# A change to a kernel

A Trainium2 kernel in raw Bass. Each change is traced through the code before it is run; then its result is given, and at the end why.

## The inputs

From the reference program:

~~~python
D_MODEL = 1024
BATCH = 1
SEQ = 128
DEPTH = 2
DEC_BATCH = 1
DEC_SEQ = 256
PAST_LEN = 128
GRID_W = 64
N_HEAD_A = 4
HD_A = 64
DV_A = 2 * HD_A
WIDTH_A = N_HEAD_A * DV_A
N_HEAD_B = 4
DK_B = 128
DV_B = 128
WIDTH_B = N_HEAD_B * DV_B
N_HEAD_C = 8
N_KV_C = 2
HD_C = 64
WIDTH_C = N_HEAD_C * HD_C
N_BRANCH = 3
D_FF = 2816
CHUNK = 64
Q_BLOCK = 128
ROPE_THETA = 10000.0
EPS = 1e-6
COL_SIZES = (
    N_HEAD_A * 2 * HD_A, N_HEAD_A * 2 * HD_A, WIDTH_A,
    N_HEAD_B * DK_B, WIDTH_B, N_HEAD_B * DK_B, N_HEAD_B * DK_B, WIDTH_B,
    WIDTH_C, N_KV_C * HD_C, N_KV_C * HD_C,
    N_BRANCH * D_MODEL,
)
COL_SPLITS = tuple(int(s) for s in np.cumsum(COL_SIZES)[:-1])
D_IN = int(sum(COL_SIZES))
kernel_name = 'hybrid_diffusion_prefix_trunk_step'
_drawn_inputs = setup_inputs
def setup_inputs(seed: int = 0) -> dict:
    key = jax.random.key(seed)
    ks = jax.random.split(key, 32)
    nrm = jax.random.normal
    f32 = jnp.float32
    d = D_MODEL
    return {
        'x_prompt': nrm(ks[0], (BATCH, SEQ, d), f32),
        'x_sample': nrm(ks[1], (DEC_BATCH, DEC_SEQ, d), f32),
        'c': nrm(ks[2], (DEC_BATCH, d), f32),
        'cache_a_k': nrm(ks[3], (DEC_BATCH, DEPTH, PAST_LEN, N_HEAD_A, 2 * HD_A), f32),
        'cache_a_v': nrm(ks[4], (DEC_BATCH, DEPTH, PAST_LEN, N_HEAD_A, DV_A), f32),
        'state_hgrn': nrm(ks[5], (DEC_BATCH, DEPTH, 2, N_HEAD_B, DK_B, DV_B), f32),
        'cache_c_k': nrm(ks[6], (DEC_BATCH, DEPTH, PAST_LEN, N_KV_C, HD_C), f32),
        'cache_c_v': nrm(ks[7], (DEC_BATCH, DEPTH, PAST_LEN, N_KV_C, HD_C), f32),
        'c_ctx': nrm(ks[8], (d,), f32),
        'ada_w': nrm(ks[9], (DEPTH, d, 9 * d), f32) * d ** -0.5,
        'ada_b': 0.02 * nrm(ks[10], (DEPTH, 9 * d), f32),
        'norm_pre': 1.0 + 0.05 * nrm(ks[11], (DEPTH, 3, d), f32),
        'norm_post': 1.0 + 0.05 * nrm(ks[12], (DEPTH, 3, d), f32),
        'ffn_gate': nrm(ks[13], (DEPTH, 2, d, D_FF), f32) * d ** -0.5,
        'ffn_up': nrm(ks[14], (DEPTH, 2, d, D_FF), f32) * d ** -0.5,
        'ffn_down': nrm(ks[15], (DEPTH, 2, D_FF, d), f32) * D_FF ** -0.5,
        'w_in': nrm(ks[16], (DEPTH, d, D_IN), f32) * d ** -0.5,
        'diff_lambda': 0.1 * nrm(ks[17], (DEPTH, 4, HD_A), f32),
        'diff_subln': 1.0 + 0.05 * nrm(ks[18], (DEPTH, DV_A), f32),
        'hgrn_lb': 0.5 * nrm(ks[19], (2, DEPTH, N_HEAD_B * DK_B), f32),
        'hgrn_gnorm': 1.0 + 0.05 * nrm(ks[20], (DEPTH, DV_B), f32),
        'gqa_qnorm': 1.0 + 0.05 * nrm(ks[21], (DEPTH, HD_C), f32),
        'gqa_knorm': 1.0 + 0.05 * nrm(ks[22], (DEPTH, HD_C), f32),
        'w_branch_a': nrm(ks[23], (DEPTH, WIDTH_A, d), f32) * WIDTH_A ** -0.5,
        'w_branch_b': nrm(ks[24], (DEPTH, WIDTH_B, d), f32) * WIDTH_B ** -0.5,
        'w_branch_c': nrm(ks[25], (DEPTH, WIDTH_C, d), f32) * WIDTH_C ** -0.5,
        'w_out': nrm(ks[26], (DEPTH, d, d), f32) * d ** -0.5,
    }
def setup_inputs(seed=0):
    import zlib
    import numpy as np
    out = dict(_drawn_inputs(seed))
    spreads = {}
    factors = {'state_hgrn': 8.0, 'gqa_qnorm': 8.0}
    for name, (base, spread) in spreads.items():
        noise = np.random.default_rng([zlib.crc32(name.encode()), seed]).standard_normal(out[name].shape)
        drawn = base * np.exp(spread * noise) if base else spread * noise
        out[name] = __import__('jax').numpy.asarray(drawn.astype(out[name].dtype))
    for name, factor in factors.items():
        out[name] = (out[name] * factor).astype(out[name].dtype)
    return out
~~~

## The kernel

This version passes the check below. Parts that the changes do not touch are left out, as marked.

~~~python
from collections import namedtuple
from contextlib import ExitStack
import math
import numpy as np
import concourse.bass as bass
from concourse import mybir
D, SEQ, LAT, DEPTH, PAST = 1024, 128, 256, 2, 128
T = SEQ + LAT
NB = T // 128
KT = D // 128
FF = 2816
FT = FF // 128
HA, HB, HC, KVC = 4, 4, 8, 2
GRID_W = 64
EPS = 1e-6
THETA = 10000.0
# ... lines 17 to 30 stand in the diff
        self.n = {}
    def start(self, key, value):
        self.n[key] = value
    def next(self, key, count=1):
        self.n[key] = self.n.get(key, 0) + count
        return self.n[key]
    def value(self, key, back=0):
        return self.n.get(key, 0) - back
def build(nc, io, out):
# ... lines 40 to 44 left out
    def at(name, shape, dt, offset):
        size = (int(np.prod(shape[1:])) * (1 if dt == u8 else 4) + 31) // 32 * 32
        return nc.alloc_sbuf_tensor_at(name, shape, dt, offset=offset), offset + size
    x, o = at("x", [128, KT, T], f32, base)
    hold, _ = at("hold", [128, 6, 1024], f32, o)
    h_hi, o = at("h_hi", [128, KT, T], f32r, o)
    h_lo, o = at("h_lo", [128, KT, T], f32r, o)
    raw, o = at("raw", [128, RAW, 1024], f32, o)
    w_hi, o = at("w_hi", [128, SPLIT, 1024], f32r, o)
    w_lo, o = at("w_lo", [128, SPLIT, 1024], f32r, o)
    R = o
    act_hi, o = at("act_hi", [128, FT, T], f32r, R)
    act_lo, R_END = at("act_lo", [128, FT, T], f32r, o)
    x_out, _ = at("x_out", [128, NB, D], f32, R)
    proj, r = at("proj", [128, P_TILES, T], f32, R)
    s_in, r = at("s_in", [128, 2, HB, 128], f32, r)
    s_mid, r = at("s_mid", [128, 2, HB, 128], f32, r)
# ... lines 62 to 67 stand in the diff
    gates = in_proj("gates", AQ, 4, f32)
    gate_b = in_proj("gate_b", AK, 8, f32)
    S_IN = R + P_TILES * T * 4
# ... lines 71 to 80 left out
    hold_sq, _ = at("hold_sq", [128, 3, 1024], f32, o - KT * T * 4)
    silu, o = at("silu", [128, 2, T], f32, o)
    prod, o = at("prod", [128, 2, T], f32, o)
    Y_END = Y + 36864
# ... lines 85 to 91 stand in the diff
    first_w, o = at("first_w", [128, 16, 1024], f32, R)
    lam_in, o = at("lam_in", [128, DEPTH, 4, 64], f32, o)
    lam_p, o = at("lam_p", [128, DEPTH * 2, 64], f32, o)
    mask_f, o = at("mask_f", [128, 2, len(LEVELS), 64], f32, o)
    assert o <= R_END
# ... lines 97 to 135 left out
    k_sum, _ = at("k_sum", [128, HB * T], f32, W1)
    scan_b, _ = at("scan_b", [128, HB * T], f32, S_IN)
# ... lines 138 to 149 left out
    con, o = at("con", [128, C_N], f32, o)
# ... lines 151 to 155 left out
    mod, o = at("mod", [128, MOD_TILES, 2], f32, o)
    tick, o = at("tick", [128, 1], f32, o)
    tick_a, o = at("tick_a", [128, 1], f32, o)
    c_col, o = at("c_col", [128, KT, 32], f32, o)
# ... lines 160 to 179 left out
    head_ones, swap = con[:, C_HEAD:C_HEAD + 128], con[:, C_SWAP:C_SWAP + 128]
    with ExitStack() as ctx:
        def pb(name, shape):
            return ctx.enter_context(nc.psum_tensor(name, shape, f32))
        X = [pb("X0", [128, 2, 512]), pb("X1", [128, 2, 512])]
# ... lines 185 to 190 stand in the diff
        hi_ready = [sem(f"hi_ready{s}") for s in range(SPLIT)]
        lo_ready = [sem(f"lo_ready{s}") for s in range(SPLIT)]
        first_in = [sem(f"first_in{n}") for n in range(16)]
        unit_done = [sem(f"unit_done{s}") for s in range(SPLIT)]
        x_free = [sem("x0_free"), sem("x1_free")]
# ... lines 196 to 202 stand in the diff
                 "c_sq_ready c_sum_ready c_root_ready c_norm_done dup_ready dup_copied "
# ... lines 204 to 206 left out
        S = {n: sem(n) for n in names}
# ... lines 208 to 212 left out
        def weight(w, L, r0, nk, col, width, f=None):
            v = w[ds(L, 1), r0:r0 + nk * 128, ds(col, width)] if f is None else \
                w[ds(L, 1), f, r0:r0 + nk * 128, ds(col, width)]
            return v.rearrange("l (k p) c -> p (l k) c", p=128)
        def halves(L, w, col, dest, rhs, tag, tiles=KT, f=None):
# ... lines 218 to 226 stand in the diff
            return Unit("w", 4, 256, weight(io[f"w_branch_{'abc'[b]}"], L, 0, 4, i * 256, 256), 0, 0, True, True, ("br", b),
                        (f"y{'abc'[b]}", i), 0, 0, 0, 0, 0)
        def between(units, riders, first=0, rest=0):
            out_, n, r = units[:first], len(units) - first - rest, len(riders)
            for j, u in enumerate(units[first:]):
                out_.append(u)
                out_ += riders[j * r // n:(j + 1) * r // n]
            return out_
        def paired(units):
            return [units[0], units[2], units[1], units[3], *units[4:]]
        def up_units(L, f):
            u = []
            for i in range(11):
                u += halves(L, "ffn_gate", i * 256, 0, "h", ("gate", i), f=f) + halves(L, "ffn_up", i * 256, 1, "h", ("up", i), f=f)
            return u
        def down_units(L, f):
            u = []
            for j in range(4):
                u += halves(L, "ffn_down", j * 256, j % 2, "act", ("y", j), FT, f)
            return u
# ... lines 247 to 264 left out
            return u
# ... lines 266 to 285 stand in the diff
        for name, units in PHASES.items():
            for j, u in enumerate(units):
                if u.kind == "w":
                    u = u._replace(n=len(W), split=len(W) % SPLIT, split_turn=len(W) // SPLIT)
                else:
                    u = u._replace(n=len(ALL) - len(W), raw=-1)
                if name[1] in ("fill", "merge"):
                    u = u._replace(dest=tiles)
                    for m in range(u.width // 128):
                        TILE_OF[name[0], u.tag[0], u.tag[1] * (u.width // 128) + m] = tiles + m
                        bank = (tiles + m) % 2 if name[1] == "fill" and j < AFTER_C else (tiles + m) % 4
                        BANK.append(bank)
                        TURN.append(turns[bank])
                        turns[bank] += 1
                    tiles += u.width // 128
                units[j] = u
                ALL.append((name, j))
# ... lines 303 to 352 stand in the diff
        @block.sync
        def _(sp):
            seen = Seen()
# ... lines 356 to 362 stand in the diff
                        if before.kind == "w":
                            sp.wait_ge(lo_ready[before.split], before.split_turn + 1)
                        else:
                            sp.wait_ge(S["ada_used"], before.n + 1)
                    sp.dma_start(raw_of(u).rearrange("p (k c) -> p k c", c=u.width), u.src).then_inc(loaded[u.raw], 16)
            sp.dma_start(con[:, 0:C_DUP], io["consts"][:, 0:C_DUP]).then_inc(S["const_in"], 16)
            sp.dma_start(rows[0:V_ROWS, 0:DEPTH, :], io["vec_rows"].rearrange("l r c -> r l c")).then_inc(S["rows_in"], 16)
            for name, r0, n, c0, w in (("c_ctx", M_CTX, KT, 0, 128), ("c", M_C, KT, 0, 128), ("hgrn_lb", M_LB, 16, 0, 128),
# ... lines 371 to 373 left out
                sp.dma_start(rows[r0:r0 + n, 2, c0:c0 + w], io[name]).then_inc(S["rows_in"], 16)
            sp.dma_start(x_rows[:, 0, :], io["x_prompt"][0]).then_inc(S["x_in"], 16)
            sp.dma_start(x_rows[:, 1:3, :], io["x_sample"][0].rearrange("(b p) c -> p b c", p=128)).then_inc(S["xs_in"], 16)
            for n, u in enumerate(PHASES["first"]):
                if n == 12:
                    stream(0, 2)
                sp.dma_start(raw_of(u).rearrange("p (k c) -> p k c", c=u.width), u.src).then_inc(first_in[u.n], 16)
            stream(2, RAW)
            sp.dma_start(con[:, C_DUP:], io["consts"][:, C_DUP:]).then_inc(S["table_in"], 16)
            sp.dma_start(lam_in[:, :, :, :], io["diff_lambda"].partition_broadcast(128)).then_inc(S["lam_in_s"], 16)
            sp.dma_start(mask_f[:, :, :, :], io["masks"]).then_inc(S["mask_in"], 16)
# ... lines 385 to 389 left out
        def _(pool):
# ... lines 391 to 430 left out
        def _(pe):
# ... lines 432 to 446 left out
            def gemm(u):
                pe.wait_ge(lo_ready[u.split], u.split_turn + 1)
                for m in range(u.width // 128):
# ... lines 450 to 453 left out
                    if m == 0 and u.width == 256:
                        mm.then_inc(S["half_done"], 1)
# ... lines 456 to 464 left out
            def ada_unit(u):
                if u.raw < 0:
# ... lines 467 to 511 stand in the diff
                    n += 1
                    pe.wait_ge(lo_ready[u.split], u.split_turn + 1)
                    if u.first:
                        pe.wait_ge(x_free[u.dest], seen.next(("xf", u.dest)))
# ... lines 516 to 522 stand in the diff
                        pe.wait_ge(lo_ready[u.split], u.split_turn + 1)
                        if u.first:
                            pe.wait_ge(x_free[u.dest], seen.next(("xf", u.dest)))
                    for m in range(2):
                        mm = product(X[u.dest][:, m, 0:T], u, m, u.k0, k == 0, k == KT - 1, (k % 4,))
# ... lines 528 to 532 left out
                    part(head[1], k)
# ... lines 534 to 550 stand in the diff
                nc.tensor.matmul(S5[:, 0:T], ones, y_sum[:, :], start=True, stop=False)
# ... lines 552 to 554 left out
            def x_sums(units):
                for k in range(KT):
# ... lines 557 to 563 stand in the diff
                for h in range(4):
# ... lines 565 to 577 left out
            def attention(kind):
# ... lines 579 to 595 left out
                def turn(n):
# ... lines 597 to 635 left out
            def recurrence():
                evicted("p", CQ - 1)
                turn_tokens(BI, [(0, X[0][:, 0, :]), (1, X[0][:, 1, :]), (2, X[1][:, 0, :])]).then_inc(S["nat_ready"], 1)
                pe.wait_ge(S["out_taken"], seen.value("out_taken"))
# ... lines 640 to 663 left out
                pe.wait_ge(S["lev_taken"], seen.value("lev_taken"))
# ... lines 665 to 692 left out
            def pairs_of_act():
                last = seen.next("act_ready", 11)
                return ("act_ready", *[min(last, last - 11 + 2 * n + 2) for n in range(6)])
# ... lines 696 to 702 stand in the diff
                pe.wait_ge(S["ctx_in"], seen.next("ctx_in", 32))
                for h in range(HA):
                    mm = nc.tensor.transpose(S6[:, h * 128:h * 128 + 128], ctx_k[:, h * 128:h * 128 + 128], ident)
# ... lines 706 to 731 left out
                nc.tensor.transpose(S6[:, 0:128], ctx_ck[:, :], ident).then_inc(S["nat_ready"], 1)
# ... lines 733 to 758 left out
            for b in range(NB):
# ... lines 760 to 763 left out
                for k in range(KT):
                    bank = (S7, S5)[k // 4][:, :] if b == 2 else X[b][:, k // 4, :]
                    mm = nc.tensor.transpose(bank[:, k % 4 * 128:k % 4 * 128 + 128],
                                             x_rows[:, b, k * 128:k * 128 + 128], ident)
# ... lines 768 to 785 stand in the diff
                stream(PHASES[L, "down1"], pairs_of_act())
                if L + 1 < DEPTH:
                    moving = gap(PHASES[L, "gap2"])
            y_sums()
            banks = [(X[0][:, 0, :], X[0][:, 1, :]), (X[1][:, 0, :], X[1][:, 1, :]), (Ab[:, :], S7[:, :])]
            for c in range(4):
                pe.wait_ge(S["x_ready"], KT + 3 * KT * DEPTH - KT + 2 * c + 2)
# ... lines 793 to 799 left out
        def _(act):
            seen = Seen()
            A = nc.scalar.activation
            def highs(upto):
                for u in W[seen.value("high"):min(upto, len(W))]:
                    seen.next("high")
                    act.wait_ge(loaded[u.raw], 16 * (u.raw_turn + 1))
                    if u.split_turn:
                        act.wait_ge(unit_done[u.split], u.split_turn)
                    A(slot(w_hi, u), raw_of(u), ACT.Copy).then_inc(hi_ready[u.split], 1)
# ... lines 810 to 826 left out
            def gate_out(u):
# ... lines 828 to 834 left out
                if kind == "gc" and m >= 4:
                    act.wait_ge(S["gate_free"], 8 * L + m - 3)
                dst, m4 = (gate_b, m) if kind == "gb" else (gates, m % 4)
                A(dst[:, m4, :], G[BANK[g]][:, 0:T], ACT.Copy).then_inc(g_free[BANK[g]], 1)
                if m % 4 == 3:
                    act.wait_ge(g_free[BANK[g]], TURN[g] + 1)
                    four = dst[:, m4 - 3:m4 + 1, :]
                    A(four, four, ACT.Sigmoid).then_inc(S["gate_ready"], 1)
# ... lines 843 to 845 left out
            def inverse_root(parts, scale, dst, src):
                for out_, sums in parts:
                    ins = A(out_, sums, ACT.Ln, bias=eps[:, 0:1], scale=scale)
                ins.then_inc(S["act_step"], 1)
                act.wait_ge(S["act_step"], seen.next("act_step"))
                return A(dst, src, ACT.Exp, scale=-0.5)
# ... lines 852 to 882 stand in the diff
                A(tick_a[:, :], eps[:, :], ACT.Silu)
            def x_squares(k0, k1):
                for k in range(k0, k1):
                    act.wait_ge(S["x_ready"], seen.next("x_ready"))
                    A(sq[:, k, :], x[:, k, :], ACT.Square).then_inc(S["x_sq_ready"], 1)
# ... lines 888 to 896 left out
            def y_square(u):
                n = seen.next("y_pairs")
                if n > 1:
                    act.wait_ge(S["y_added"], n - 1 - (n - 1) // 4)
                    act.wait_ge(S["sum_ready"], seen.value("sum_ready"))
                A(prod[:, :, :], X[u.dest][:, :, 0:T], ACT.Square).then_inc(S["y_sq_ready"], 1)
# ... lines 903 to 921 left out
            def attention(kind):
# ... lines 923 to 929 left out
                def copy(n):
# ... lines 931 to 935 left out
                    A(pT[:, 0:cs, 0:w], X[n % 2][:, 0:cs, 0:w], ACT.Copy).then_inc(S["turned_copied"], 1)
# ... lines 937 to 946 left out
            def mixer_loads(L):
                act.dma_start(ctx_k[:, :], io["cache_a_k"][ds(L, 1)].rearrange("l t c -> t (l c)")).then_inc(S["ctx_in"], 16)
                act.dma_start(ctx_v[:, :], io["cache_a_v"][ds(L, 1)].rearrange("l t c -> t (l c)")).then_inc(S["ctx_in"], 16)
            def mixer(L):
# ... lines 951 to 964 left out
                act.dma_start(ctx_cv[:, :], io["cache_c_v"][ds(L, 1)].rearrange("l t c -> t (l c)")).then_inc(S["ctx_c_in"], 16)
# ... lines 966 to 974 left out
                A(c_kd[:, :, :], X[1][:, :, :], ACT.Copy).then_inc(S["dup_copied"], 1)
# ... lines 976 to 984 left out
                A(br[2][0][:, :, :], proj[:, CQ:CQ + 4, :], ACT.Copy).then_inc(S["br_hi_ready"], 1)
# ... lines 986 to 1020 left out
                A(br[1][0][:, :, :], proj[:, BQ:BQ + 4, :], ACT.Copy).then_inc(S["br_hi_ready"], 1)
                fill(3)
                for u in PHASES[L, "merge"]:
                    for m in (2 * u.tag[1], 2 * u.tag[1] + 1):
                        act.wait_ge(S["sum_made"], 8 * L + m + 1)
                        A(mg[m][0][:, m % 4, :], gate_b[:, m, :], ACT.Copy).then_inc(S["mg_hi_ready"], 1)
# ... lines 1027 to 1029 left out
            A(c_col[:, :, 0:2].rearrange("p k g -> p g k"), misc[:, 0:16].rearrange("p (g k) -> p g k", g=2), ACT.Silu) \
                .then_inc(S["c_ready"], 1)
            A(lb[:, 1, :, :], lb_d[:, :, :], ACT.Sigmoid)
# ... lines 1033 to 1045 stand in the diff
            h_highs(2, KT)
            silu_table()
            for L in range(DEPTH):
                stream(PHASES[L, "up0"], {"gate": gate_silu})
                if L == 0:
                    act.wait_ge(S["lam_ready"], 1)
# ... lines 1052 to 1070 stand in the diff
                b, a = n % NB, n // NB
                act.wait_ge(S["y_turned"], n + 1)
                A(x_out[:, b, a * 512:a * 512 + 512], ((X[0], X[1])[b][:, a, :] if b < 2 else (Ab, S7)[a][:, :]), ACT.Copy) \
# ... lines 1074 to 1079 left out
        def _(dve):
# ... lines 1081 to 1085 left out
            def step(ins):
                ins.then_inc(S["dve_step"], 1)
# ... lines 1088 to 1122 stand in the diff
                else:
                    dve.wait_ge(unit_done[u.split], u.split_turn + 1)
            def fill(count):
                for u in PHASES[L, "fill"][seen.next("fill", count) - count - 58 * L:][:count]:
                    kind, i = u.tag
                    if kind == "p":
                        tile_wait(u, 0)
                        V.tensor_scalar(proj[:, i, :], G[BANK[u.dest]][:, 0:T], 1.0, None, MUL).then_inc(g_free[BANK[u.dest]], 1)
                    if kind in ("ya", "yc"):
                        if i % 2 == 0:
                            dve.wait_ge(S["gate_ready"], 6 * L + i // 2 + 1 + 2 * (kind == "yc"))
                        for m in range(2):
# ... lines 1135 to 1139 left out
                            else:
# ... lines 1141 to 1143 left out
                                V.tensor_tensor(acc(t), acc(t), gates[:, t % 4, :], ADD).then_inc(S["gate_free"], 1)
            def merge():
                def low(t):
                    dve.wait_ge(S["mg_hi_ready"], 8 * L + t + 1)
                    V.tensor_tensor(mg[t][1][:, t % 4, :], gate_b[:, t, :], mg[t][0][:, t % 4, :], SUB).then_inc(S["mg_ready"], 1)
                dve.wait_ge(S["gate_ready"], 6 * L + 6)
                dve.wait_ge(S["gate_free"], 8 * L + 8)
                for u in PHASES[L, "merge"]:
                    for m in range(2):
# ... lines 1153 to 1157 left out
                        V.tensor_tensor(gate_b[:, t, :], gate_b[:, t, :], acc(t), ADD).then_inc(S["sum_made"], 1)
# ... lines 1159 to 1166 left out
            def shifts(L, n):
                dve.wait_ge(S["mod_taken"], MOD_READY[L, 3 * n])
                m0 = 3 * n * KT
                step(V.tensor_tensor(mB[:, :, :], mod[:, m0:m0 + KT, :], layer_vec(L, m0), ADD))
            def scales(L, n):
                dve.wait_ge(S["mod_taken"], MOD_READY[L, 3 * n + 1])
                m0 = (3 * n + 1) * KT
# ... lines 1174 to 1176 left out
            def marked(ins):
                ins.then_inc(S["dve_step"], 1)
                return seen.next("dve_step")
            GROUPS = list(enumerate(((0, SEQ), (SEQ, T))))
            def first_pre():
                dve.wait_ge(S["root_ready"], seen.next("root_ready"))
                step(V.reciprocal(root[:, :], root[:, :]))
# ... lines 1184 to 1198 stand in the diff
                dve.wait_ge(S["norm_ready"], seen.next("my_norm", KT))
# ... lines 1200 to 1207 left out
            def pre():
# ... lines 1209 to 1213 left out
                def times_root(k):
                    dve.wait_ge(S["dve_step"], made[k])
# ... lines 1216 to 1229 left out
            def post_factors(L, n):
                dve.wait_ge(S["mod_taken"], MOD_READY[L, 3 * n + 2])
                m0 = (3 * n + 2) * KT
# ... lines 1233 to 1243 left out
                        V.tensor_tensor(x[:, t, :], x[:, t, :], y[:, t, :], ADD).then_inc(S["x_ready"], 2)
                    else:
                        for k in (2 * c, 2 * c + 1):
                            V.tensor_tensor(x[:, k, :], x[:, k, :], y[:, k, :], ADD).then_inc(S["x_ready"], 1)
# ... lines 1248 to 1255 left out
            def y_out():
                def go(u, i):
# ... lines 1258 to 1262 left out
                    ins.then_inc(x_free[u.dest], 1)
                    dve.wait_ge(x_free[u.dest], seen.next(("mine", u.dest)))
# ... lines 1265 to 1366 left out
            def recurrence():
# ... lines 1368 to 1383 left out
                def products(n):
# ... lines 1385 to 1389 left out
                    first, second = (k, q) if d == 0 else (q, k)
# ... lines 1391 to 1457 left out
            def mixer(L):
# ... lines 1459 to 1465 left out
                V.tensor_copy(ctx_kT[:, :, :].rearrange("p h c -> p (h c)"), S6[:, :]).then_inc(S["nat_copied"], 1)
# ... lines 1467 to 1506 left out
            V.memset(c_col[:, :, :], 0.0).then_inc(S["c_zero"], 1)
# ... lines 1508 to 1523 left out
                    V.tensor_copy(xb[:, 1], S5[:, :].rearrange("p (k t) -> p k t", k=4)).then_inc(S["x_ready"], KT)
# ... lines 1525 to 1530 left out
            def factors(L, n):
                def early():
                    if (L, n) != (DEPTH - 1, 2):
# ... lines 1534 to 1547 stand in the diff
                    dve.wait_ge(S["mask_in"], 16)
                    V.tensor_copy(masks[:, :, :, :], mask_f[:, :, :, :])
                stream(PHASES[L, "up0"], {"up": up_out})
                post_factors(L, 0)
# ... lines 1552 to 1558 stand in the diff
                    step(V.tensor_tensor(neg_lam[:, :], neg_lam[:, :], con[:, C_LAM:C_LAM + DEPTH], SUB))
# ... lines 1560 to 1562 left out
                post_factors(L, 1)
# ... lines 1564 to 1570 stand in the diff
                post()
            for n in (3, 5):
                b = n % NB
                dve.wait_ge(S["y_turned"], n + 1)
                V.tensor_copy(x_out[:, b, 512:], X[0][:, 1, :] if b == 0 else S7[:, :]).then_inc(S["rows_out_ready"], 1)
def constants():
    con = np.zeros((128, C_N), np.float32)
# ... lines 1578 to 1592 left out
    con[:, C_COS:C_COS + LAT] = np.cos(ang)
    con[:, C_SIN:C_SIN + LAT] = np.sin(ang)
# ... lines 1595 to 1602 stand in the diff
        second = i % par >= par // 2
# ... lines 1604 to 1620 left out
def kernel(**inputs):
# ... lines 1622 to 1631 left out
    io = {n: nc.dram_tensor(f"in_{n}", a.shape, mybir.dt.from_np(a.dtype), kind="ExternalInput").ap()
# ... lines 1633 to 1637 left out
~~~

## The check

Each version is built for the chip and then run in the instruction-level simulator with its race detector on. The run must end, and the outputs must be finite and agree with the reference within bounds. A version can fail by a data race, a semaphore race, a deadlock, NaN or inf, wrong values, a read of memory that it has not written, or a refusal by the build. The simulator fills memory that was never written with NaN and refuses most reads of bytes that still belong to an earlier tile.

## Change 1, to the kernel above

~~~diff
--- before.py
+++ after.py
@@ -17,14 +17,14 @@
 MODS = 9
 MOD_TILES = MODS * KT
 LAM_INIT = [0.8 - 0.6 * math.exp(-0.3 * l) for l in range(DEPTH)]
-RAW, SPLIT, HOLD = 4, 4, 9
+RAW, SPLIT, HOLD, GAP = 4, 4, 18, 24
 AQ, AK, AV, BQ, BI, BFF, BFB, BG, CQ, CK, CV = 0, 4, 8, 12, 16, 20, 24, 28, 32, 36, 37
 P_TILES = 38
 GATE_COL = P_TILES * 128
 LEVELS = [128, 64, 32, 16, 8, 4, 2]
 V_PRE, V_POST, V_ROWS = MOD_TILES, MOD_TILES + 3 * KT, MOD_TILES + 6 * KT
 M_CTX, M_C, M_LB, M_SUB, M_GN, M_QN, M_KN, M_ROWS = 0, 8, 16, 32, 34, 36, 38, 40
-C_ID, C_ONE, C_HEAD, C_SWAP, C_LAM, C_SEL, C_DUP, C_COS, C_SIN, C_N = 0, 128, 256, 384, 512, 516, 520, 776, 1032, 1288
+C_ID, C_ONE, C_HEAD, C_SWAP, C_LAM, C_DUP, C_COS, C_SIN, C_N = 0, 128, 256, 384, 512, 516, 772, 1028, 1284
 Unit = namedtuple("Unit", "kind nk width src dest k0 first last rhs tag n raw raw_turn split split_turn")
 class Seen:
     def __init__(self):
@@ -62,6 +62,10 @@
     assert r <= R_END
     acc_e, r = at("acc_e", [128, 6, T], f32, r)
     R_END = max(R_END, r)
+    hold_c, r = at("hold_c", [128, 2, 1024], f32, R + 2 * FT * T * 4)
+    assert r <= R_END
+    hold_b, _ = at("hold_b", [128, 3, 1024], f32, R + FT * T * 4)
+    hold_a, _ = at("hold_a", [128, 4, 1024], f32, R + 4 * T * 4)
     def in_proj(name, tile, tiles, dt):
         return at(name, [128, tiles, T], dt, R + tile * T * 4)[0]
     acc_c = in_proj("acc_c", CK, 2, f32)
@@ -85,7 +89,7 @@
     assert o <= Y_END
     y_sum, o = at("y_sum", [128, T], f32, o)
     root, o = at("root", [128, T], f32, o)
-    ada_row, o = at("ada_row", [128, 512], f32, o)
+    ada_t, o = at("ada_t", [128, 256], f32, o)
     assert o <= Y_END
     rows, o = at("rows", [128, 3, 128], f32, Y)
     x_rows, o = at("x_rows", [128, NB, D], f32, o)
@@ -185,6 +189,7 @@
         Ab = pb("Ab", [128, 512])
         S5, S6, S7 = pb("S5", [128, 512]), pb("S6", [128, 512]), pb("S7", [128, 512])
         G = [Ab, S7, S5, S6]
+        MOD = [Ab, S7, S6]
         def sem(name):
             return ctx.enter_context(nc.semaphore(name))
         loaded = [sem(f"loaded{s}") for s in range(RAW + HOLD)]
@@ -196,7 +201,7 @@
         g_free = [sem(f"g{b}_free") for b in range(4)]
         names = ("const_in table_in mask_in rows_in lam_in_s lam_ready x_in xs_in rows_turned vec_ready c_ready c_zero x_turned x_copied x_ready "
                  "x_sq_ready y_sq_ready y_added sum_ready root_ready norm_ready hh_ready h_ready silu_ready act_ready "
-                 "dve_step act_step half_done gate_ready gate_free sum_made mg_hi_ready ada_used ada_copied mod_turned mod_taken "
+                 "dve_step act_step half_done gate_ready gate_free sum_made mg_hi_ready ada_used ada_copied mod_taken "
                  "proj_ready ctx_in nat_ready nat_copied nat_out swap_ready rope_done scores_ready max_ready "
                  "probs_ready comb_ready turned_ready turned_copied out_ready out_taken "
                  "o_sq_ready o_sum_ready o_root_ready br_ready br_hi_ready split_ready "
@@ -218,9 +223,8 @@
             return [Unit("w", min(4, tiles - k0), 256, weight(io[w], L, k0 * 128, min(4, tiles - k0), col, 256, f), dest, k0,
                          k0 == 0, k0 + 4 >= tiles, rhs, tag, 0, 0, 0, 0, 0) for k0 in range(0, tiles, 4)]
         def ada(L, m0, m1):
-            return [Unit("ada", 4, 256, weight(io["ada_w"], L, k0 * 128, 4, g * 512 + j * 256, 256), j, k0, j + k0 == 0,
-                         j == 1 and k0 == 4, "c", g, 0, 0, 0, 0, 0)
-                    for g in range(2 * m0, 2 * m1) for j in range(2) for k0 in (0, 4)]
+            return [Unit("ada", 1, 1024, weight(io["ada_w"], L, k * 128, 1, m * 1024, 1024), 0, k, k == 0, k == KT - 1, "c", m,
+                         0, 0, 0, 0, 0) for m in range(m0, m1) for k in range(KT)]
         def tile(L, col, tag):
             return Unit("w", KT, 128, weight(io["w_in"], L, 0, KT, col, 128), 0, 0, True, True, "h", tag, 0, 0, 0, 0, 0)
         def branch(L, b, i):
@@ -266,20 +270,19 @@
         AFTER_C = 32
         PHASES, W = {"first": ada(0, 1, 2) + ada(0, 0, 1)}, []
         for L in range(DEPTH):
-            riders = ada(L, 2, 6) if L == 0 else ada(L, 2, 6)[16:]
-            PHASES[L, "up0"] = between(paired(up_units(L, 0)), riders[:24], SPLIT)
-            PHASES[L, "down0"] = between(down_units(L, 0), riders[24:], 0, 6)
-            PHASES[L, "gap0"] = ada(L, 6, 8)
+            riders = ada(L, 2, 5) if L == 0 else []
+            PHASES[L, "up0"] = between(paired(up_units(L, 0)), riders[:16], SPLIT)
+            PHASES[L, "down0"] = between(down_units(L, 0), riders[16:], 0, 6)
+            PHASES[L, "gap0"] = ada(L, 5, 8)
             PHASES[L, "proj"] = paired(proj_units(L))
             PHASES[L, "fill"] = fill_units(L)
             PHASES[L, "merge"] = merge_units(L)
             PHASES[L, "out"] = out_units(L)
-            riders = ada(L, 8, 9) + (ada(L + 1, 0, 2) if L + 1 < DEPTH else [])
-            PHASES[L, "gap1"] = riders[:16]
-            PHASES[L, "up1"] = between(paired(up_units(L, 1)), riders[16:], SPLIT)
+            PHASES[L, "gap1"] = ada(L, 8, 9) + (ada(L + 1, 0, 2) if L + 1 < DEPTH else [])
+            PHASES[L, "up1"] = paired(up_units(L, 1))
             PHASES[L, "down1"] = down_units(L, 1)
             if L + 1 < DEPTH:
-                PHASES[L, "gap2"] = ada(L + 1, 2, 5)[:16]
+                PHASES[L, "gap2"] = ada(L + 1, 2, 5)
         ALL, TILE_OF, tiles = [], {}, 0
         BANK, TURN, turns = [], [], [0] * 4
         ALL = []
@@ -303,50 +306,66 @@
                 if u.kind == "w":
                     W.append(u)
         ALL = [(name, j) for name, j in ALL if name != "first"]
-        READER, BEHIND = {}, {}
+        PLACE = [*range(14), *range(18, 22)]
+        READERS, BEHIND = {}, {}
         for name, units in PHASES.items():
-            if name[1][:3] == "gap":
-                last = [u for u in PHASES[name[0], {"gap0": "up0", "gap1": "fill", "gap2": "up1"}[name[1]]] if u.kind == "w"][-1]
-                for j in range(min(HOLD, len(units))):
-                    BEHIND[last.n + (4 if name[1] == "gap1" else 8) + j] = (name, j)
-                READER[name] = last
+            if name[1][:3] != "gap":
+                continue
+            L, n = name[0], {"gap0": 0, "gap1": 1, "gap2": 2}[name[1]]
+            last = [u for u in PHASES[L, ("up0", "fill", "up1")[n]] if u.kind == "w"][-1]
+            y_units = [u for u in PHASES[L, ("down0", "out", "down1")[n]] if u.kind == "w"]
+            if n == 1:
+                READERS[name] = [last] * 9 + [y_units[3]] * 9
+                behind = [last.n + 4 + j for j in range(9)] + [last.n + 16 + j for j in range(9)]
+            else:
+                READERS[name] = [last] * 11 + [y_units[18 + i] for i in (1, 1, 1, 1, 2, 2, 3)]
+                behind = [last.n + 8 + j for j in range(11)]
+            for j, at_ in zip(PLACE, behind):
+                if j < len(units):
+                    BEHIND.setdefault(at_, []).append((name, j))
+            if len(units) == GAP:
+                BEHIND.setdefault(y_units[-1].n + SPLIT, []).extend(
+                    (name, j) for j in ((14, 15, 16, 17, 22, 23) if n == 1 else
+                                        (11, 12, 13, 18, 14, 19, 20, 15, 21, 16, 17, 22, 23)))
         order, late = [], []
         for name, j in ALL:
             u = PHASES[name][j]
             if u.kind == "ada":
-                if name not in READER or j >= HOLD:
+                if name not in READERS:
                     late.append((SPLIT, name, j))
                 continue
             order.append((name, j))
             late = [(n - 1, *v) for n, *v in late]
             order += [(a, b) for n, a, b in late if n == 0]
             late = [v for v in late if v[0]]
-            if u.n in BEHIND:
-                order.append(BEHIND[u.n])
-        assert not late
+            order += BEHIND.get(u.n, [])
+        assert not late and len(order) == len(ALL)
         ALL, RING = order, []
         for g, (name, j) in enumerate(ALL):
-            if name in READER and j < HOLD:
-                turn = list(READER).index(name)
-                ALL[g] = PHASES[name][j] = PHASES[name][j]._replace(raw=RAW + j, raw_turn=turn)
+            if name in READERS and j in PLACE:
+                turn = list(READERS).index(name)
+                ALL[g] = PHASES[name][j] = PHASES[name][j]._replace(raw=RAW + PLACE.index(j), raw_turn=turn)
             else:
                 n = len(RING)
                 ALL[g] = PHASES[name][j] = PHASES[name][j]._replace(raw=n % RAW, raw_turn=n // RAW)
                 RING.append(ALL[g])
-        READER = list(READER.values())
+        READERS = list(READERS.values())
         W = [u for units in PHASES.values() for u in units if u.kind == "w"]
         MOD_READY, groups = {}, 0
         for u in [u for units in PHASES.values() for u in units if u.kind == "ada" and u.last]:
             groups += 1
-            MOD_READY[sum(m == u.tag // 2 for _, m in MOD_READY) if u.tag % 2 == 0 else
-                      sum(m == u.tag // 2 for _, m in MOD_READY) - 1, u.tag // 2] = groups
+            MOD_READY[sum(m == u.tag for _, m in MOD_READY), u.tag] = groups
         END = {name: max([u.n + 1 for u in units if u.kind == "w"], default=0) for name, units in PHASES.items()}
         PRELUDE, LEVEL_FILL = 2, [(n + 1) * 14 // len(ITEMS) - n * 14 // len(ITEMS) for n in range(len(ITEMS))]
         def raw_of(u):
             if u.raw < 0:
                 return first_w[:, u.n, :]
             if u.raw >= RAW:
-                return hold_sq[:, u.raw - RAW, :] if u.raw < RAW + 3 else hold[:, u.raw - RAW - 3, :]
+                n = u.raw - RAW
+                for place, size in ((hold_sq, 3), (hold, 6), (hold_c, 2), (hold_b, 3), (hold_a, 4)):
+                    if n < size:
+                        return place[:, n, :]
+                    n -= size
             return raw[:, u.raw, 0:u.nk * u.width]
         def slot(t, u):
             return t[:, u.split, 0:u.nk * u.width]
@@ -356,7 +375,7 @@
             def stream(n0, n1):
                 for u in ALL[n0:n1]:
                     if u.raw >= RAW:
-                        reader = READER[u.raw_turn]
+                        reader = READERS[u.raw_turn][u.raw - RAW]
                         sp.wait_ge(unit_done[reader.split], reader.split_turn + 1)
                     elif u.raw_turn:
                         before = RING[u.raw_turn * RAW + u.raw - RAW]
@@ -467,45 +486,27 @@
                     pe.wait_ge(first_in[u.n], 16)
                 else:
                     pe.wait_ge(loaded[u.raw], 16 * (u.raw_turn + 1))
-                g = u.n // 4
-                if u.first and g >= 2:
-                    pe.wait_ge(S["ada_copied"], g - 1)
-                w = raw_of(u).rearrange("p (k c) -> p k c", c=256)
-                for k in range(4):
-                    mm = nc.tensor.matmul(G[g % 2][32 * k:32 * k + 32, u.dest * 256:u.dest * 256 + 256], c_col[:, u.k0 + k, :],
-                                          w[:, k, :], start=u.k0 == 0, stop=u.k0 == 4, tile_position=(0, 32 * k))
+                g = u.n // KT
+                if u.first and g >= 3:
+                    pe.wait_ge(S["ada_copied"], g - 2)
+                w = raw_of(u).rearrange("p (t q c) -> p q t c", q=4, c=32)
+                for q in range(4):
+                    mm = nc.tensor.matmul(MOD[g % 3][32 * q:32 * q + 32, 0:256].rearrange("p (t c) -> p t c", c=32),
+                                          c_col[:, u.k0, :], w[:, q, :, :], start=u.first, stop=u.last, tile_position=(0, 32 * q))
                 mm.then_inc(S["ada_used"], 1)
-            def ada_turn(u):
-                g = u.n // 4
-                seen.next("turn")
-                pe.wait_ge(S["ada_copied"], g + 1)
-                if g:
-                    pe.wait_ge(S["mod_taken"], g)
-                for m in range(4):
-                    mm = nc.tensor.matmul(S6[:, 2 * m:2 * m + 2], ada_row[:, m * 128:m * 128 + 128], con[:, C_SEL:C_SEL + 2],
-                                          start=True, stop=True)
-                mm.then_inc(S["mod_turned"], 1)
-            pending = []
-            def turn_pending():
-                if pending:
-                    ada_turn(pending.pop())
-            def ada_step(u):
-                ada_unit(u)
-                turn_pending()
                 if u.last:
-                    pending.append(u)
+                    seen.next("group")
             def stream(units, moving=None):
                 units = list(units)
                 if callable(moving):
                     head = [u for u in units if u.kind == "w"][:4]
                     moving(head)
-                    turn_pending()
                     units = [u for u in units if u not in head]
                     moving = None
                 n = 0
                 for u in units:
                     if u.kind == "ada":
-                        ada_step(u)
+                        ada_unit(u)
                         continue
                     if moving and n < len(moving) - 1:
                         pe.wait_ge(S[moving[0]], moving[1 + n])
@@ -516,7 +517,6 @@
                     for m in range(2):
                         mm = product(X[u.dest][:, m, 0:T], u, m, u.k0, u.first, u.last)
                     mm.then_inc(unit_done[u.split], 1)
-                    turn_pending()
             def by_tiles(head):
                 def part(u, k):
                     if k % 4 == 0:
@@ -534,17 +534,15 @@
                 for k in range(4, KT):
                     pe.wait_ge(S["h_ready"], seen.next("h_ready"))
                     part(head[2], k)
-                turn_pending()
                 for k in range(4, KT):
                     part(head[3], k)
             def gap(units):
                 y_sums()
-                for u in units[:8]:
-                    ada_step(u)
+                for u in units[:len(units) // 2]:
+                    ada_unit(u)
                 x_sums([])
-                turn_pending()
-                for u in units[8:]:
-                    ada_step(u)
+                for u in units[len(units) // 2:]:
+                    ada_unit(u)
                 return by_tiles
             def y_sums():
                 pe.wait_ge(S["y_added"], seen.next("y_added", 3))
@@ -557,7 +555,7 @@
                     pe.wait_ge(S["x_sq_ready"], seen.next("x_sq_ready"))
                     mm = nc.tensor.matmul(S5[:, 0:T], ones, sq[:, k, :], start=k == 0, stop=k == KT - 1)
                     if k % 2 and k // 2 < len(units):
-                        ada_step(units[k // 2])
+                        ada_unit(units[k // 2])
                 mm.then_inc(S["sum_ready"], 1)
             def head_sums():
                 pe.wait_ge(S["o_sq_ready"], seen.next("o_sq_ready"))
@@ -696,7 +694,7 @@
             def mixer():
                 pe.wait_ge(S["proj_ready"], seen.next("proj_ready", 6))
                 pe.wait_ge(S["table_in"], 16)
-                pe.wait_ge(S["mod_taken"], seen.value("turn"))
+                pe.wait_ge(S["ada_copied"], seen.value("group"))
                 turn_tokens(AV, [(0, X[0][:, 0, :]), (1, X[0][:, 1, :])]).then_inc(S["nat_ready"], 1)
                 turn_tokens(AV, [(2, X[1][:, 0, :])])
                 turn_tokens(AK, [(0, X[1][:, 1, :])]).then_inc(S["nat_ready"], 1)
@@ -768,18 +766,15 @@
                 mm.then_inc(S["x_turned"], 1)
             pe.wait_ge(S["c_ready"], 1)
             for u in PHASES["first"][:4]:
-                ada_step(u)
+                ada_unit(u)
             x_sums(PHASES["first"][4:7])
             for u in PHASES["first"][7:]:
-                ada_step(u)
-            turn_pending()
+                ada_unit(u)
             moving = by_tiles
             for L in range(DEPTH):
                 stream(PHASES[L, "up0"], moving)
                 stream(PHASES[L, "down0"], pairs_of_act())
-                turn_pending()
                 stream(PHASES[L, "proj"], gap(PHASES[L, "gap0"]))
-                turn_pending()
                 mixer()
                 stream(PHASES[L, "out"], ("mg_ready", 8 * L + 4, 8 * L + 8))
                 stream(PHASES[L, "up1"], gap(PHASES[L, "gap1"]))
@@ -852,31 +847,11 @@
             def root_of_sums():
                 act.wait_ge(S["sum_ready"], seen.next("sum_ready"))
                 A(root[:, :], S5[:, 0:T], ACT.Sqrt, bias=eps[:, 0:1], scale=1.0 / D).then_inc(S["root_ready"], 1)
-            def ada_rows(u):
-                g = u.n // 4
-                act.wait_ge(S["ada_used"], u.n + 1)
-                act.wait_ge(S["mod_turned"], g)
-                A(ada_row[:, :], G[g % 2][:, :], ACT.Copy).then_inc(S["ada_copied"], 1)
-            def ada_take(u):
-                act.wait_ge(S["mod_turned"], u.n // 4 + 1)
-                A(mod[:, 4 * u.tag:4 * u.tag + 4, :].rearrange("p m g -> p (m g)"), S6[:, 0:8], ACT.Copy) \
-                    .then_inc(S["mod_taken"], 1)
-            def gap(units):
+            def gap():
                 root_of_sums()
-                groups = [u for u in units if u.last]
-                ada_rows(groups[0])
-                x_squares(0, 2)
-                ada_take(groups[0])
-                ada_rows(groups[1])
-                x_squares(2, KT)
+                x_squares(0, KT)
                 root_of_sums()
-                ada_take(groups[1])
-                if len(groups) == 4:
-                    ada_rows(groups[2])
                 h_highs(0, KT)
-                if len(groups) == 4:
-                    ada_take(groups[2])
-                    ada_rows(groups[3])
             def root_table():
                 A(tick_a[:, :], eps[:, :], ACT.Sqrt)
             def silu_table():
@@ -1033,13 +1008,7 @@
             A(omlb[:, 1, :, :], lb_d[:, :, :], ACT.Sigmoid, scale=-1.0)
             A(tick_a[:, :], eps[:, :], ACT.Sqrt)
             x_squares(0, KT)
-            first = [u for u in PHASES["first"] if u.last]
-            ada_rows(first[0])
-            ada_take(first[0])
             root_of_sums()
-            for u in first[1:3]:
-                ada_rows(u)
-                ada_take(u)
             highs(2)
             h_highs(0, 2)
             highs(SPLIT)
@@ -1052,19 +1021,19 @@
                     A(lam_s[:, :, :], lam_s[:, :, :], ACT.Exp).then_inc(S["c_ready"], 1)
                 root_table()
                 stream(PHASES[L, "down0"], {"y": y_square})
-                gap(PHASES[L, "gap0"])
+                gap()
                 mixer_loads(L)
                 stream(PHASES[L, "proj"], {})
                 mixer(L)
                 root_table()
                 stream(PHASES[L, "out"], {"y": y_square})
-                gap(PHASES[L, "gap1"])
+                gap()
                 silu_table()
                 stream(PHASES[L, "up1"], {"gate": gate_silu})
                 root_table()
                 stream(PHASES[L, "down1"], {"y": y_square})
                 if L + 1 < DEPTH:
-                    gap(PHASES[L, "gap2"])
+                    gap()
                     silu_table()
             root_of_sums()
             for n in (0, 1, 2, 4):
@@ -1088,35 +1057,25 @@
                 dve.wait_ge(S["dve_step"], seen.next("dve_step"))
             def wide(v, n):
                 return v.unsqueeze(1).broadcast_to([128, n, v.shape[-1]])
-            def ada_rows(u):
+            def ada_take(u):
+                g = u.n // KT
                 dve.wait_ge(S["ada_used"], u.n + 1)
-                dve.wait_ge(S["mod_turned"], u.n // 4)
-                V.tensor_copy(ada_row[:, :], G[u.n // 4 % 2][:, :]).then_inc(S["ada_copied"], 1)
-            def ada_take(u):
-                dve.wait_ge(S["mod_turned"], u.n // 4 + 1)
-                V.tensor_copy(mod[:, 4 * u.tag:4 * u.tag + 4, :].rearrange("p m g -> p (m g)"), S6[:, 0:8]) \
+                V.transpose(ada_t[:, :], MOD[g % 3][:, 0:256]).then_inc(S["ada_copied"], 1)
+                dve.wait_ge(S["ada_copied"], g + 1)
+                V.tensor_copy(mod[:, KT * u.tag:KT * u.tag + KT, :], ada_t[:, :].rearrange("p (t c) -> p t c", c=32)[:, :, 0:2]) \
                     .then_inc(S["mod_taken"], 1)
-                dve.wait_ge(S["mod_taken"], u.n // 4 + 1)
+                dve.wait_ge(S["mod_taken"], g + 1)
             def stream(units, outputs, early=None):
-                turn = None
                 for u in units:
                     if u.kind == "ada":
                         if u.last:
-                            if turn:
-                                ada_take(turn)
-                            ada_rows(u)
-                            turn = u
+                            ada_take(u)
                         continue
                     if u.last and u.tag[0] in outputs:
                         dve.wait_ge(unit_done[u.split], u.split_turn + 1)
                         outputs[u.tag[0]](u, u.tag[1])
-                    if turn:
-                        ada_take(turn)
-                        turn = None
                     if early and u.first and u.tag == ("y", 3):
                         early()
-                if turn:
-                    ada_take(turn)
             def tile_wait(u, m):
                 if m == 0 and u.width == 256:
                     dve.wait_ge(S["half_done"], seen.next("half_done"))
@@ -1184,15 +1143,15 @@
                 for c in range(4):
                     t = slice(2 * c, 2 * c + 2)
                     made = marked(V.tensor_tensor(sq[:, t, :], x[:, t, :], wide(root[:, :], 2), MUL))
+                first = [u for u in PHASES["first"] if u.last]
+                ada_take(first[0])
                 scales(0, 0)
                 dve.wait_ge(S["dve_step"], made)
                 for k in range(KT):
                     for g, (t0, t1) in GROUPS:
                         ins = V.tensor_scalar(sq[:, k, t0:t1], sq[:, k, t0:t1], mA[:, k, g:g + 1], None, MUL)
                 made = marked(ins)
-                last = [u for u in PHASES["first"] if u.last][-1]
-                ada_rows(last)
-                ada_take(last)
+                ada_take(first[1])
                 dve.wait_ge(S["dve_step"], made)
                 shifts(0, 0)
                 dve.sem_inc(S["norm_ready"], KT)
@@ -1534,14 +1493,14 @@
                         shifts(L + n // 2, (n + 1) % 3)
                         scales(L + n // 2, (n + 1) % 3)
                 return early
-            def last_group(units):
-                groups = [u for u in units if u.last]
-                if len(groups) == 4:
-                    ada_take(groups[3])
+            def take_groups(units):
+                for u in units:
+                    if u.last:
+                        ada_take(u)
             for L in range(DEPTH):
                 if L:
                     pre()
-                    last_group(PHASES[L - 1, "gap2"])
+                    take_groups(PHASES[L - 1, "gap2"])
                 else:
                     first_pre()
                     layer_lambda()
@@ -1552,7 +1511,7 @@
                 stream(PHASES[L, "down0"], {"y": y_out()}, factors(L, 0))
                 post()
                 pre()
-                last_group(PHASES[L, "gap0"])
+                take_groups(PHASES[L, "gap0"])
                 if L == 0:
                     dve.wait_ge(S["c_ready"], 2)
                     step(V.tensor_tensor(neg_lam[:, :], lam_s[:, :, 1], lam_s[:, :, 0], SUB))
@@ -1564,7 +1523,7 @@
                 stream(PHASES[L, "out"], {"y": y_out()}, factors(L, 1))
                 post()
                 pre()
-                last_group(PHASES[L, "gap1"])
+                take_groups(PHASES[L, "gap1"])
                 stream(PHASES[L, "up1"], {"up": up_out})
                 post_factors(L, 2)
                 stream(PHASES[L, "down1"], {"y": y_out()}, factors(L, 2))
@@ -1595,8 +1554,6 @@
     for l in range(DEPTH):
         con[:, C_LAM + l] = LAM_INIT[l]
         con[:, C_LAM + DEPTH + l] = 1.0 - LAM_INIT[l]
-    for g in range(2):
-        con[:, C_SEL + g] = i % 32 == g
     masks = np.zeros((128, 2, len(LEVELS), 128), np.float32)
     for n, par in enumerate(LEVELS):
         same = i[:, None] // par == i[None, :] // par
~~~

### Trace

1. Hunks in order.
   - Constants: `HOLD` 9→18, `GAP` 24, `C_SEL` dropped.
   - New buffers `hold_c`, `hold_b`, `hold_a`; `ada_row` replaced by `ada_t` [128, 256].
   - `MOD = [Ab, S7, S6]`; semaphore `mod_turned` dropped.
   - `ada` units become one k tile by 1024 columns, eight per group.
   - Phases are re-dealt: gap0, gap1 and gap2 of layer 0 get 24 units each.
   - `PLACE`, `READERS` and `BEHIND` set a new DMA order; `raw_of` and the SP wait follow.
   - PE `ada_unit` is rewritten and its pending turns removed; the mixer wait changes.
   - ACT loses its ada work; DVE gains `ada_take` with `V.transpose`, and `take_groups`.
   - The selector constants are removed.

2. Space. One tile row is 384*4 = 1536 B. The act pair takes 2*22*1536 = 67584 B. `proj` takes 58368, and `s_in` and `s_mid` 4096 each, reaching 66560, which is under 67584. `acc_e` adds 9216, so `R_END` is R+75776. `hold_c` spans 67584 to 75776, so its assert holds with equality. `ada_t` takes 1024 B where `ada_row` took 2048. No refusal here.

3. Does `hold_c` hit the early `lam_p` and `mask_f`, which span 67584 to 72192? Yes in bytes. Its first load waits for the last up0 unit. DVE copies `mask_f` before `stream(PHASES[L, "up0"], {"up": up_out})`, and that last unit needs x_free increments from later DVE work. Ordered.

4. `hold_b` and `hold_a` over act in gap0 and gap2. `hold_a` starts at act_hi tile 4. Its four slots end at tiles 6.67, 9.33, 12 and 14.67, and the readers are down units 19, 20, 20, 21, covering k up to 7, 11, 11, 15. `hold_b` covers act_lo tiles 0 to 7, and its reader is unit 19, with k up to 7. All four-tile counts fit. For gap1, the places of the mg buffers are in left-out lines, so that overlap is not settled.

5. Ada arithmetic. For `q`, `w[:, q, :, :]` takes columns t*128+32q+c, and the output lands at partition 32q+g, column 32t+c. The 32×32 block transpose gives `ada_t[32q+c, 32t+g]`, and columns 0:2 of each block are g = 0, 1, so `mod[32q+c, t, g]` is right. VectorE transposes in 32×32 blocks and may read PSUM, as the Trainium skill states. `start=u.first` clears bits per bank and quadrant, and each q has its own quadrant. Operands close.

6. PSUM reuse: `if u.first and g >= 3: pe.wait_ge(S["ada_copied"], g - 2)` covers three rotating banks: g=3 needs two copies, g=7 needs five. `ada_t` is reused only after `mod_taken` reaches g+1. Mixer: `pe.wait_ge(S["ada_copied"], seen.value("group"))` covers all groups before S6 serves transposes and S7 serves the fill products. Ordered.

7. Counts: layer 0 has first 2 groups, riders 3, gap0 3, gap1 1; layer 1 has 2 in gap1, 3 in gap2, 3 in gap0, 1 in its own gap1. That is nine per layer. `between` with an empty rider list appends nothing.

8. DMA order for gap0. The held j = 0..10 go behind last.n+8 to +18. At `y_units[-1].n + SPLIT` the list is 11, 12, 13, 18, 14, 19, 20, 15, 21, 16, 17, 22, 23. Ring members are 14, 15, 16, 17, 22, 23. Unit 22 takes the slot of 14, so SP waits for 14 to be used; by then 0 to 13 are all issued. PE can reach 14. Unit 23 waits for 15, likewise reachable. Gap2 uses the same list. No cycle.

9. DMA order for gap1, layer 0. Let F be the last fill unit's number. The merge count is 4: eight tiles per layer are signalled (`8 * L + m + 1` with m from `2 * u.tag[1]`), two per unit. So merge is F+1..F+4. Out has 8 units (4 columns, two k halves), F+5..F+12, and up1 starts at F+13.
   - `behind` gives j=0..8 at F+4..F+12, then `last.n + 16 + j`: unit 9 at F+16, 10 at F+17, 11 at F+18, 12 at F+19, 13 at F+20, 18 to 21 at F+21 to F+24.
   - The extension is at `y_units[-1].n + SPLIT` = F+12+4 = F+16, with (14, 15, 16, 17, 22, 23).
   - `order += BEHIND.get(u.n, [])` then yields: up1[3], 9, 14, 15, 16, 17, 22, 23, up1[4], 10, up1[5], 11, and so on.

10. Can SP pass that stretch? Ring sequence: up1[0], up1[1], up1[2], up1[3], 14, 15, 16, 17, 22, 23, up1[4]. Units 14 to 17 take slots of up1[0..3] and wait on `lo_ready`, which is met once out frees the split slots. Unit 22's predecessor, `RING[u.raw_turn * RAW + u.raw - RAW]`, is four earlier: unit 14, of kind "ada". SP therefore executes `sp.wait_ge(S["ada_used"], before.n + 1)` for unit 14.

11. Who increments `ada_used` that far? PE in `gap` runs `units[:len(units) // 2]`, j=0..11, in order, then the rest. At j=10, `pe.wait_ge(loaded[u.raw], 16 * (u.raw_turn + 1))` needs the DMA of unit 10 into `hold_c[1]`. For gap1 `raw_turn` is 1, since gap0 came first, so gap0's load does not satisfy it. That DMA stands on SP's queue after 22, 23 and up1[4]. PE waits for unit 10's load, SP waits for PE to use unit 14, and unit 14 follows 10 on PE. A closed cycle.

12. Could another queue load unit 10, or the merge count loosen it? Only SP's `stream` over `ALL` issues these loads. With eight merge units the extension would lie at F+20, behind unit 10's load. `gate_b` has 8 tiles, and `mg_ready` thresholds 8L+4 and 8L+8 allow only four. The cycle stands regardless of timing.

13. Weighing. Earlier parts of layer 0 (first, riders, gap0, mixer) show no fault in the printed lines. The unseen mg placement against `hold_a` and `hold_b` is only a possible race; loads of units 11 to 13 and 18 to 21 come after the blocked wait, so they would not be issued. The certain fault is the SP–PE cycle in layer 0's gap1. The forecast is that the kernel deadlocks there.

Verdict before the run: it deadlocks (chance of passing: 5 in 100).

### Result

The version failed with a data race.

~~~text
RaceCondition: Single-core race (core 0)
WRITE(sq_108) without proper synchronization with prior op READ(hold_sq_109) which is PE instruction #1783, but this WRITE is only synchronized with PE instructions through #1782.
Prior Instruction I-4777 :  PE Matmult wait:S[ada_copied]>=3 out=[dt.float32@S6_set:[[512, 32], [1, 256]]] in=[dt.float32@hold_sq_109_set:[[3072, 128], [128, 8], [1, 32]], dt.float32@c_col_166_set:[[256, 128], [1, 32]]] start_tensor_calc=True stop_tensor_calc=False tile_size=(128, 32) tile_position=(0, 0) 
Current Instruction I-16581 : ACT Activation wait:S[x_ready]>=9 out=[dt.float32@sq_108_set:[[3072, 128], [1, 384]]] in=[dt.float32@x_49_set:[[3072, 128], [1, 384]], 0, 1, 0] func=ActivationFunctionType.Square  update:S[x_sq_ready]++1
~~~

## Trying a fix

Three `hold_sq` slots cover `sq`: 3 * 1024 = 8 * 384 = 3072. PE #1783, with wait 3 and output S6, starts group 5, the first of gap0; ACT I-16581 squares into `sq` while unit 0 may be read. The removed `ada_rows(groups[0])` had supplied the wait on `ada_used`; ACT needs it for units 0 to 2 before `x_squares`. The same slip: layer 1's gap1 has eight units, so half leaves 4 to 7 behind `x_sums`, though `hold` covers `h_hi` and `h_lo`; twelve restores the order. Steps 9 to 11 hold: gap1's units 10 to 13 must precede 22, whose load waits for PE to use 14. Grouping them at last.n + 16 issues 18 to 21 sooner, and the place of `mg` is left out, so all nine should wait for the last out unit.

~~~diff
--- before.py
+++ after.py
@@ -316,6 +316,6 @@
             y_units = [u for u in PHASES[L, ("down0", "out", "down1")[n]] if u.kind == "w"]
             if n == 1:
-                READERS[name] = [last] * 9 + [y_units[3]] * 9
-                behind = [last.n + 4 + j for j in range(9)] + [last.n + 16 + j for j in range(9)]
+                READERS[name] = [last] * 9 + [y_units[-1]] * 9
+                behind = [last.n + 4 + j for j in range(9)] + [last.n + 16] * 9
             else:
                 READERS[name] = [last] * 11 + [y_units[18 + i] for i in (1, 1, 1, 1, 2, 2, 3)]
@@ -539,8 +539,8 @@
             def gap(units):
                 y_sums()
-                for u in units[:len(units) // 2]:
+                for u in units[:GAP // 2]:
                     ada_unit(u)
                 x_sums([])
-                for u in units[len(units) // 2:]:
+                for u in units[GAP // 2:]:
                     ada_unit(u)
                 return by_tiles
@@ -848,6 +848,7 @@
                 act.wait_ge(S["sum_ready"], seen.next("sum_ready"))
                 A(root[:, :], S5[:, 0:T], ACT.Sqrt, bias=eps[:, 0:1], scale=1.0 / D).then_inc(S["root_ready"], 1)
-            def gap():
+            def gap(units):
                 root_of_sums()
+                act.wait_ge(S["ada_used"], units[2].n + 1)
                 x_squares(0, KT)
                 root_of_sums()
@@ -1022,5 +1023,5 @@
                 root_table()
                 stream(PHASES[L, "down0"], {"y": y_square})
-                gap()
+                gap(PHASES[L, "gap0"])
                 mixer_loads(L)
                 stream(PHASES[L, "proj"], {})
@@ -1028,5 +1029,5 @@
                 root_table()
                 stream(PHASES[L, "out"], {"y": y_square})
-                gap()
+                gap(PHASES[L, "gap1"])
                 silu_table()
                 stream(PHASES[L, "up1"], {"gate": gate_silu})
@@ -1034,5 +1035,5 @@
                 stream(PHASES[L, "down1"], {"y": y_square})
                 if L + 1 < DEPTH:
-                    gap()
+                    gap(PHASES[L, "gap2"])
                     silu_table()
             root_of_sums()
~~~

PE runs units 0 to 2 before `x_sums` without needing any new square, so ACT's wait ends and orders `sq`. The sum now follows every read of `hold` in all gaps. In gap1 the DMA order issues 0 to 13 before 14, and out needs none of them. No space or count changes. The risk is an unseen use of the bytes under `hold_a`, `hold_b` or `ctx_k`, or another hidden fault; passing is likelier than not. Chance of passing: 72 in 100.

The patched version passed the check.

The pass confirms that these hunks together suffice in the check; the patched version was not run on a chip. It cures the `sq` race, while no run tested the eight-unit or DMA-order hunk alone. Moving the nine readers to `y_units[-1]` was a precaution about the left-out place of `mg`; it may add more order than needed and gives up the overlap of those loads with the later out units.

## Why change 1 failed

The deciding rule, from the message and the code, is that a write must be ordered after every earlier read by another engine of bytes it aliases. Before the change ACT's own evacuation kept it, through its wait on `ada_used`; the waits on `sum_ready` and `x_ready` stop at work PE issued before the ada units. The Trainium skill's architecture page calls unsynchronised engine access to one memory a real hazard. A late PE matmul on a chip could therefore let squares replace weights.

The trace in hindsight. Step 1 noted "ACT loses its ada work", yet no later step listed the waits that went with it. Step 13 then found no fault in the printed lines of early layer 0, although the deleted `act.wait_ge(S["ada_used"], u.n + 1)`, the `hold_sq` offset, and `gap` calling `y_sums()` before `ada_unit` were all printed.

Steps 2 to 4 checked `hold_c`, `hold_b` and `hold_a`, but never the older `hold_sq`, nor `hold` over `h_hi` and `h_lo` when gap1 has eight units. Step 6 also misstates a count: for g=3 the code waits for g − 2 = 1 copy, not two, and one is enough because g=3 reuses only the bank of group 0.

The cycle of steps 9 to 12 recounts correctly, but the failing run stopped at the race in gap0, before gap1. The patched version puts units 9 to 13 and 18 to 21 at F+16, ahead of the extension in the list. No run tried the old order with the race mended.

To carry over. When an evacuation moves from one engine to another, list each wait the first engine loses. Check whether that engine next writes a buffer aliasing what the awaited instructions read, here `sq` over `hold_sq`.
